# A change to a kernel

A Trainium2 kernel in Tile. Each change is traced through the code before it is run; then its result is given, and at the end why.

## The inputs

From the reference program:

~~~python
D_MODEL = 1024
BATCH = 1
SEQ = 512
DEPTH = 1
CONV_WIDTH = D_MODEL // 2
CONV_KERNEL = 31
N_HEADS = 8
HEAD_DIM = 64
ATT_WIDTH = N_HEADS * HEAD_DIM
N_BRANCH = 2
D_FF = -(-8 * D_MODEL // (3 * 256)) * 256
IN_COLS = 2 * CONV_WIDTH + 3 * ATT_WIDTH + N_BRANCH * D_MODEL
Q_BLOCK = 128
EPS = 1e-6
RET_HEADS = 8
RET_HEAD_DIM = 64
RET_WIDTH = RET_HEADS * RET_HEAD_DIM
RET_CHUNK = 128
MLA_HEADS = 8
MLA_NOPE_DIM = 64
MLA_ROPE_DIM = 32
MLA_V_DIM = 64
MLA_Q_RANK = 256
MLA_KV_RANK = 128
MLA_WIDTH = MLA_HEADS * MLA_V_DIM
MIX_WIDTH = RET_WIDTH + MLA_WIDTH
IN_WIDTH = 4 * RET_WIDTH + MLA_Q_RANK + MLA_KV_RANK + MLA_ROPE_DIM
D_FF_2 = 2816
CONV_WIDTH_2 = 3
ROPE_BASE = 10000.0
_drawn_inputs = setup_inputs
def setup_inputs(seed=0):
    out = dict(first_inputs(seed))
    for name, value in second_inputs(seed + 1).items():
        if name != "x":
            out[name + "_2"] = value
    return out
def setup_inputs(seed=0):
    import zlib
    import numpy as np
    out = dict(_drawn_inputs(seed))
    spreads = {}
    factors = {'pre_mix_g': 3.869,
     'post_mix_g': 3.693,
     'pre_ffn_g': 3.872,
     'post_ffn_g': 5.016,
     'conv_b': 4.258,
     'conv_ln_g': 6.907,
     'conv_ln_b': 7.653,
     'attn_norm_w_2': 3.933,
     'ret_gn_w_2': 8.0,
     'mla_q_norm_w_2': 8.0,
     'mla_kv_norm_w_2': 8.0,
     'ffn_norm_w_2': 13.995,
     'conv_b_2': 27.351,
     'final_norm_w_2': 8.355}
    for name, (base, spread) in spreads.items():
        noise = np.random.default_rng([zlib.crc32(name.encode()), seed]).standard_normal(out[name].shape)
        drawn = base * np.exp(spread * noise) if base else spread * noise
        out[name] = __import__('jax').numpy.asarray(drawn.astype(out[name].dtype))
    for name, factor in factors.items():
        out[name] = (out[name] * factor).astype(out[name].dtype)
    return out
~~~

## The kernel

This version passes the check below. Parts that the changes do not touch are left out, as marked.

~~~python
from contextlib import ExitStack
import numpy as np
import concourse.bass as bass
import concourse.tile as tile
from concourse import mybir
F32 = mybir.dt.float32
F32R = mybir.dt.float32r
BF16 = mybir.dt.bfloat16
I32 = mybir.dt.int32
AF = mybir.ActivationFunctionType
ALU = mybir.AluOpType
AX = mybir.AxisListType
PSUM = bass.MemoryType.PSUM
D = 1024
S = 512
KB = 8
NT = 4
NH = 8
DFF = 2816
NF = DFF // 128
TAPS = 31
EPS = 1e-6
NEG = -1e30
PI = float(np.float32(np.pi))
TWO_PI = 2.0 * np.pi
INV_FREQ = [float.fromhex(t) for t in """
# ... lines 27 to 35 left out
VEC = (
# ... lines 37 to 41 left out
VOFF = {}
NVEC = 0
# ... lines 44 to 46 left out
ROWS = ("post_mix_g", "ga1", "post_ffn_g", "ga2", "final_norm_w_2")
C_ID, C_STRICT, C_CAUSAL, C_KDEC, C_QDEC, C_FREQ = 0, 128, 256, 384, 416, 448
NCONST = 480
ORDER = (
# ... lines 51 to 54 left out
STICK_FILL = (
# ... lines 56 to 58 left out
WIN_OF = {"q": 8, "k": 12}
ORDER += [("win", 8), ("win", 12)]
for _f in STICK_FILL:
    ORDER += [(n, m) if n == "gate" else ("win", WIN_OF[n] + m) for n, m in _f]
for _p in range(4):
    ORDER += [("gate", 2 * _p), ("gate", 2 * _p + 1), ("cout", _p), ("aout", _p)]
# ... lines 65 to 69 left out
for _g in (1, 0, 2):
    ORDER += [("win2", 4 * _g + i) for i in range(4)]
ORDER += [("rg", 0), ("rg", 1), ("uq", 0), ("uq", 1), ("ukv", 0), ("rg", 2), ("rg", 3)]
ORDER += [("wo2", k) for k in range(8)]
for _m in range(NF):
    ORDER += [("up", _m), ("up", NF + _m)]
ORDER += [("down", k) for k in range(NF)]
AOFF = (0, 512, 896, 1152)
AGRP = ((0,), (1,), (2, 3))
NST = 2
def build(tc, nc, a, stop=None):
    stacks = []
    def pool(name, bufs=1, side="left", **kw):
        s = ExitStack()
        p = s.enter_context(tc.tile_pool(name=name, bufs=bufs, side=side, reuse_waits="tile", **kw))
        stacks.append(s)
        return p, s
    def close(*ss):
        for s in ss:
            s.close()
    def finish():
        for s in reversed(stacks):
            s.close()
    def dumpit(name, ap):
        if name in a:
            nc.sync.dma_start(out=a[name], in_=ap)
# ... lines 96 to 101 left out
    def pt():
        ps_t = psT.tile([128, 512], F32, tag="t", name="ps_t")
        return ps_t
    def pp():
        ps_p = psP.tile([128, 512], F32, tag="p", name="ps_p")
        return ps_p
    vec = const.tile([128, NVEC], F32)
    cst = const.tile([128, NCONST], F32)
    identb = const.tile([128, 128], BF16)
    strictb = const.tile([128, 128], BF16)
    causalb = const.tile([128, 128], BF16)
    ones = const.tile([128, 128], F32)
    mhalf = const.tile([128, 8], F32)
    eps1k = const.tile([128, 1], F32)
    zero = const.tile([128, 1], F32)
    halfpi = const.tile([128, 1], F32)
    cact = const.tile([128, 8], F32)
    adab1 = const.tile([128, 48], F32)
    modA = const.tile([128, 2, 8], F32)
    modB = const.tile([128, 2, 8], F32)
    an32 = const.tile([128, 16], F32)
    lat = const.tile([128, 3], F32)
    cos2 = const.tile([128, NT, 64], F32)
    sin2 = const.tile([128, NT, 64], F32)
    cosp = const.tile([128, NT, 32], F32)
    sinp = const.tile([128, NT, 32], F32)
    hh = hpool.tile([128, KB, S], F32R)
    hl = hpool.tile([128, KB, S], F32R)
    ident = cst[:, C_ID:C_ID + 128]
    def vcol(name, i):
        o = VOFF[name] + i
        return vec[:, o:o + 1]
    class W:
# ... lines 135 to 137 left out
        count = 0
        pool_lo = staticmethod(lambda n: True)
    def emit_slab():
        key = ORDER[W.nxt]
        W.nxt += 1
        src = a["w_" + key[0]][key[1]]
        n = src.shape[1]
        w_st = ring.tile([128, 1024], F32, tag="st", bufs=NST, name="w_st")
        w_hi = ring.tile([128, 1024], F32R, tag="hi", bufs=4, name="w_hi")
        w_lo = ring.tile([128, 1024], F32R, tag="lo", bufs=4, name="w_lo")
        nc.sync.dma_start(out=w_st[:, :n], in_=src)
        nc.scalar.copy(w_hi[:, :n], w_st[:, :n])
        W.count += 1
        lo_of(w_lo[:, :n], w_st[:, :n], w_hi[:, :n], nc.gpsimd if W.pool_lo(W.count) else nc.vector)
        W.ready[key] = (w_hi, w_lo)
    def prefetch(n):
        while W.nxt < min(len(ORDER), W.got + n):
            emit_slab()
    def slab(key, ahead=2):
        assert ORDER[W.got] == key, (ORDER[W.got], key)
        W.got += 1
        if W.nxt < W.got:
            emit_slab()
        prefetch(ahead)
        return W.ready.pop(key)
    def mm3(out, lh, ll, rh, rl, start, stop):
        nc.tensor.matmul(out=out, lhsT=lh, rhs=rh, start=start, stop=False)
        nc.tensor.matmul(out=out, lhsT=lh, rhs=rl, start=False, stop=False)
        nc.tensor.matmul(out=out, lhsT=ll, rhs=rh, start=False, stop=stop)
    def lo_of(out, src, hi, eng=None):
        (eng or nc.vector).tensor_tensor(out=out, in0=src, in1=hi.bitcast(F32), op=ALU.subtract)
    def mtile(ps, w, rh, rl, nk, width, c0=0, t0=0, t1=S):
        wh, wl = w
        for k in range(nk):
            c = k * width + c0
            mm3(
                ps[:, t0:t1], wh[:, c:c + 128], wl[:, c:c + 128],
                rh[:, k, t0:t1], rl[:, k, t0:t1], k == 0, k == nk - 1,
            )
    def transposes(ps, srcs):
        for j, s in enumerate(srcs):
            r = s.shape[1]
            nc.tensor.transpose(out=ps[:r, j * 128:(j + 1) * 128], in_=s, identity=ident)
    def rstd(ss0, ss1, n_eps):
        q = sm.tile([128, 1], F32, tag="q", name="q")
        if ss1 is None:
            nc.vector.tensor_tensor(out=q, in0=ss0, in1=n_eps, op=ALU.add)
        else:
            nc.vector.scalar_tensor_tensor(
                out=q, in0=ss0, scalar=ss1, in1=n_eps, op0=ALU.add, op1=ALU.add
            )
        r = sm.tile([128, 1], F32, tag="r", name="r")
        nc.gpsimd.tensor_tensor(out=r, in0=q, in1=mhalf[:, 0:1], op=ALU.pow)
        return r
    def sumsq(src, jp):
        ss = sm.tile([128, 1], F32, tag="ss", name="ss")
        junk = jp.tile([128, 1024], BF16, tag="junk", name="junk", bufs=1)
        n = src.shape[1]
        nc.scalar.activation(out=junk[:, :n], in_=src, func=AF.Square, accum_out=ss)
        return ss
    def norm_of(x_t, jp, xn):
        r = rstd(sumsq(x_t, jp), None, eps1k)
        nc.vector.tensor_scalar(out=xn, in0=x_t, scalar1=r, scalar2=None, op0=ALU.mult)
    def evac_h(ps, kb, t0, n, sc, bi, ep):
        dh = hh[:, kb, t0:t0 + n]
        dl = hl[:, kb, t0:t0 + n]
        if bi is None:
            nc.scalar.activation(out=dh, in_=ps, func=AF.Identity, scale=sc)
            nc.vector.scalar_tensor_tensor(
                out=dl, in0=ps, scalar=sc, in1=dh.bitcast(F32), op0=ALU.mult, op1=ALU.subtract
            )
        else:
            nc.scalar.activation(out=dh, in_=ps, func=AF.Identity, scale=sc, bias=bi)
            hf = ep.tile([128, 512], F32, tag="hf", name="hf", bufs=2)
            nc.vector.tensor_scalar(
                out=hf[:, :n], in0=ps, scalar1=sc, scalar2=bi, op0=ALU.mult, op1=ALU.add
            )
            lo_of(dl, hf[:, :n], dh, nc.gpsimd)
    def to_h(xns, t0, scale, bias, ep):
        n = len(xns) * 128
        for kb in range(KB):
            ps = pt()
            transposes(ps, [xn[:, kb * 128:(kb + 1) * 128] for xn in xns])
            evac_h(ps[:, :n], kb, t0, n, scale(kb), bias(kb) if bias else None, ep)
    def gemm_tok(keys, operand, ncols, resident, seg=1):
        halves = (ncols + 511) // 512
        w = ncols // halves
        banks = {}
        for tt in range(NT):
            for hf in range(halves):
                banks[tt, hf] = (pt if tt == 0 and halves == 2 else pp)()
        nk = len(keys)
        ws = {}
        def run(ks, tts, hfs=range(halves)):
            for kk in ks:
                wh, wl = ws[kk]
                for j in range(seg):
                    rh, rl = operand(kk * seg + j)
                    for tt in tts:
                        hs = slice(tt * 128, tt * 128 + 128)
                        for hf in hfs:
                            c = j * ncols + hf * w
                            mm3(
                                banks[tt, hf][:, :w], rh[:, hs], rl[:, hs], wh[:, c:c + w], wl[:, c:c + w],
                                kk == 0 and j == 0, kk == nk - 1 and j == seg - 1,
                            )
        for kk in range(nk - resident):
            ws[kk] = slab(keys[kk])
            run([kk], range(NT))
        tail = range(nk - resident, nk)
        for kk in tail:
            ws[kk] = slab(keys[kk], 2 if kk < nk - 1 else 0)
        for tt in range(NT):
            for hf in range(halves):
                run(tail, (tt,), (hf,))
            if tt == NT - 1:
                prefetch(2)
            yield tt, banks
    def h_operand(k):
        return hh[:, k, :], hl[:, k, :]
    def update(banks, tt, x_in, x_out, grow, bp):
        if grow is None:
            for hf in range(2):
                cs = slice(512 * hf, 512 * hf + 512)
                nc.vector.tensor_tensor(out=x_out[:, cs], in0=banks[tt, hf], in1=x_in[:, cs], op=ALU.add)
            return
        r = rstd(sumsq(banks[tt, 0], bp), sumsq(banks[tt, 1], bp), eps1k)
        for hf in range(2):
            cs = slice(512 * hf, 512 * hf + 512)
            y = bp.tile([128, 512], F32, tag="y", name="y", bufs=2)
            nc.vector.scalar_tensor_tensor(
                out=y, in0=banks[tt, hf], scalar=r, in1=grow[:, cs], op0=ALU.mult, op1=ALU.mult
            )
            (nc.vector if hf == 0 else nc.gpsimd).tensor_tensor(
                out=x_out[:, cs], in0=x_in[:, cs], in1=y, op=ALU.add
            )
    def boundary(gen, x_in, x_out, grow, scale, bias, bp, after=None):
        xns = []
        for tt, banks in gen:
# ... lines 277 to 280 left out
            xn = bp.tile([128, D], F32, tag="xn", name="xn", bufs=3)
# ... lines 282 to 286 left out
    class ADA:
        pool, tag, bufs = ring, "st", NST
    def ada_acc(chunk, ap_):
        accs = []
        for hf in range(2):
            ad = ADA.pool.tile([128, 4, 256], F32, tag=ADA.tag, bufs=ADA.bufs, name="ad")
            nc.sync.dma_start(out=ad, in_=a["ada"][chunk][:, 4 * hf:4 * hf + 4, :])
            accs.append((ad, ap_.tile([128, 256], F32, tag=f"acc{hf}", name="acc", bufs=1)))
        for b in range(4):
            for hf, (ad, acc) in enumerate(accs):
                sc = cact[:, 4 * hf + b:4 * hf + b + 1]
                if b == 0:
                    nc.vector.tensor_scalar(out=acc, in0=ad[:, b, :], scalar1=sc, scalar2=None, op0=ALU.mult)
                else:
                    nc.vector.scalar_tensor_tensor(
                        out=acc, in0=ad[:, b, :], scalar=sc, in1=acc, op0=ALU.mult, op1=ALU.add
# ... lines 303 to 321 left out
    def ga_row(i, grow, ap_, q, gp=None):
        cs = slice(q * 256, (q + 1) * 256)
        gr = (gp or ap_).tile([128, 2, 256], F32, tag="gr", name="gr", bufs=1)
        for j in range(2):
# ... lines 326 to 342 left out
    cacc = endp.tile([128, 4, S], F32)
    of = endp.tile([128, 4, S], F32)
    gat = endp.tile([128, 8, S], F32)
# ... lines 346 to 348 left out
    xs = xin.tile([128, NT, D], F32)
    pos = xin.tile([128, NT], I32)
    for tt in range(NT):
        (nc.scalar if tt % 2 else nc.sync).dma_start(out=xs[:, tt, :], in_=a["x"][tt * 128:(tt + 1) * 128, :])
    nc.gpsimd.dma_start(out=cst, in_=a["const"])
    nc.gpsimd.dma_start(out=pos, in_=a["positions"])
    nc.scalar.activation(out=cact, in_=vec[:, 0:8], func=AF.Silu)
    for _n in ("pre_mix_g", "pre_ffn_g"):
        _o = VOFF[_n]
# ... lines 358 to 378 left out
    def rotary():
        posf = xin.tile([128, NT], F32)
        ang = xin.tile([128, NT, 32], F32)
        rn = xin.tile([128, NT, 32], F32)
# ... lines 383 to 403 left out
        nc.vector.tensor_scalar(out=ang, in0=ang, scalar1=PI, scalar2=-PI, op0=ALU.min, op1=ALU.max)
        nc.scalar.activation(out=sin2[:, :, 32:64], in_=ang, func=AF.Sin)
        nc.scalar.activation(out=rn, in_=ang, func=AF.Abs)
        nc.scalar.activation(out=cos2[:, :, 0:32], in_=rn, func=AF.Sin, scale=-1.0, bias=halfpi)
        nc.vector.tensor_copy(cos2[:, :, 32:64], cos2[:, :, 0:32])
        nc.vector.tensor_scalar(
# ... lines 410 to 414 left out
        nc.vector.tensor_copy(sinp[:, :, 16:32], sin2[:, :, 32:64:2])
    glu_ps = [pp() for _ in range(6)]
    ADA.pool, ADA.tag, ADA.bufs = adp, "ad", 6
    for kb in range(KB):
        ada_cols(0, kb, "pre_mix_g", accp)
        ps = pt()
        transposes(ps, [xs[:, tt, kb * 128:(kb + 1) * 128] for tt in range(NT)])
        evac_h(ps, kb, 0, S, modA[:, 0, kb:kb + 1], modB[:, 0, kb:kb + 1], adp)
        wh, wl = slab(("glu", kb))
        for j in range(6):
            mm3(
                glu_ps[j], wh[:, j * 128:(j + 1) * 128], wl[:, j * 128:(j + 1) * 128],
                hh[:, kb, :], hl[:, kb, :], kb == 0, kb == KB - 1,
            )
    ADA.pool, ADA.tag, ADA.bufs = ring, "st", NST
    rotary()
    close(adp_s, xin_s)
    dumpit("d_h", hh.bitcast(F32))
    vpool, v_s = pool("vpool")
    v1 = vpool.tile([128, NT, NH, 128], F32R)
    cpool, c_s = pool("cpool")
    upad = cpool.tile([128, 4, TAPS - 1 + S], F32)
# ... lines 437 to 440 left out
    def glu_evac(m, val, gate):
        sg = etmp.tile([128, S], F32, tag="sg", name="sg")
        nc.scalar.activation(out=sg, in_=gate, func=AF.Sigmoid)
        nc.vector.tensor_tensor(out=upad[:, m, TAPS - 1:], in0=sg, in1=val, op=ALU.mult)
    def conv_all():
        for m0 in (0, 2):
            for j in range(TAPS):
                for m in (m0, m0 + 1):
                    if j == 0:
# ... lines 450 to 452 left out
                        )
                    else:
                        nc.vector.scalar_tensor_tensor(
                            out=cacc[:, m, :], in0=upad[:, m, j:j + S], scalar=vcol("conv_w", 4 * j + m),
                            in1=cacc[:, m, :], op0=ALU.mult, op1=ALU.add,
                        )
                if j % 3 == 2:
                    yield
        for tt in range(NT):
            ps = pt()
            transposes(ps, [cacc[:, m, tt * 128:(tt + 1) * 128] for m in range(4)])
            st = sm.tile([128, 6], F32, tag="bst", name="st")
            mv = sm.tile([128, 2], F32, tag="bmv", name="mv")
            nc.vector.bn_stats(out=st, in_=ps)
            nc.vector.bn_aggr(out=mv, in_=st)
            q = sm.tile([128, 1], F32, tag="q", name="q")
            nc.vector.tensor_scalar(out=q, in0=mv[:, 1:2], scalar1=EPS, scalar2=None, op0=ALU.add)
            r = sm.tile([128, 1], F32, tag="r", name="r")
            nc.gpsimd.tensor_tensor(out=r, in0=q, in1=mhalf[:, 0:1], op=ALU.pow)
            nc.vector.tensor_scalar(
                out=upad[:, tt, TAPS - 1:], in0=ps, scalar1=mv[:, 0:1], scalar2=r, op0=ALU.subtract, op1=ALU.mult
            )
            yield
        for m in range(4):
            ps = pt()
            transposes(ps, [upad[:, tt, TAPS - 1 + m * 128:TAPS - 1 + (m + 1) * 128] for tt in range(NT)])
            s = etmp.tile([128, S], F32, tag="sg", name="s")
            nc.scalar.activation(
                out=s, in_=ps, func=AF.Sigmoid, scale=vcol("conv_ln_g", m), bias=vcol("conv_ln_b", m)
            )
            nc.vector.tensor_scalar(
                out=cacc[:, m, :], in0=ps, scalar1=vcol("conv_ln_g", m), scalar2=vcol("conv_ln_b", m),
                op0=ALU.mult, op1=ALU.add,
            )
            nc.gpsimd.tensor_tensor(out=cacc[:, m, :], in0=cacc[:, m, :], in1=s, op=ALU.mult)
            yield
    for m in range(3):
        glu_evac(m, glu_ps[m], glu_ps[3 + m])
    val = pp()
    mtile(val, slab(("win", 3)), hh, hl, KB, 128)
    gate = pp()
    mtile(gate, slab(("win", 7)), hh, hl, KB, 128)
    glu_evac(3, val, gate)
    conv = conv_all()
    def step(g, n=1):
        for _ in range(n):
            next(g, None)
    def evac_v(ps, vt):
        src = (ps if len(ps.shape) == 3 else ps.rearrange("p (h e) -> p h e", e=64))
        nc.scalar.copy(vt[:, :, 0:64], src)
        lo_of(vt[:, :, 64:128], src, vt[:, :, 0:64])
    step(conv, 2)
    gen = gemm_tok([("v", i) for i in range(4)], h_operand, 512, 2, seg=2)
    for tt, vb in gen:
        evac_v(vb[tt, 0], v1[:, tt])
    def halves_of(b):
        return slice(64 * b, 64 * b + 64), slice(64 - 64 * b, 128 - 64 * b)
    def evac_stat(ps, p):
        t = []
        for b in range(2):
            st = p.tile([128, S], F32R, tag=f"st{b}", name=f"st{b}")
            o, z = halves_of(b)
            nc.scalar.copy(st[o], ps[o])
            lo_of(st[z], ps[o], st[o])
            t.append(st)
        return t
    def evac_mov(ps, p):
        t = []
        ml = p.tile([128, S], F32R, tag="ml", name="ml")
        for b in range(2):
            mt = p.tile([128, S], F32R, tag=f"mv{b}", name=f"mv{b}")
            o, z = halves_of(b)
            nc.scalar.copy(mt[o], ps[o])
            nc.scalar.copy(mt[z], ps[o])
            lo_of(ml[o], ps[o], mt[o])
            t.append(mt)
        return t, ml
    def a_tiles(p):
        ah, al = {}, {}
        for g, n in enumerate((512, 384, 384)):
            ah[g] = p.tile([128, n], F32R, tag=f"ah{g}", name="ah", bufs=2)
            al[g] = p.tile([128, n], F32R, tag=f"al{g}", name="al", bufs=2)
        return ah, al
    def a_slice(at, kb, c0, n):
        g = min(kb, 2)
        c = (256 if kb == 3 else 0) + c0
        return at[g][:, c:c + n]
    def a_transposes(blocks, p):
        ah, al = a_tiles(p)
        for g, grp in enumerate(AGRP):
            ps = pt()
            srcs = [blocks[i][:, kb * 128:(kb + 1) * 128] for kb in grp for i in range(kb, NT)]
            transposes(ps, srcs)
            n = 128 * len(srcs)
            nc.scalar.copy(ah[g][:, :n], ps[:, :n])
            lo_of(al[g][:, :n], ps[:, :n], ah[g][:, :n])
        return ah, al
    def av(vt, h, at, bank=pt):
        ps = bank()
        for kb in range(NT):
            n = S - kb * 128
            for j in range(2):
                nc.tensor.matmul(
                    out=ps[:, kb * 128:S], lhsT=vt(kb, h), rhs=a_slice(at[j], kb, 0, n),
                    start=(kb == 0 and j == 0), stop=(kb == NT - 1 and j == 1),
                )
        return ps
    def combine(ps, h, dst, p):
        o, z = halves_of(h % 2)
        part = p.tile([128, S], F32, tag="part", name="part", bufs=1)
        nc.scalar.copy(part[o], ps[z])
        nc.vector.tensor_tensor(out=dst[o], in0=ps[o], in1=part[o], op=ALU.add)
    def stick_head(h):
# ... lines 566 to 569 left out
        for i in range(NT):
            n = (i + 1) * 128
            qb = slice(i * 128, n)
            z = pp()
            nc.tensor.matmul(out=z[:, :n], lhsT=qs[b][:, qb], rhs=ks[b][:, :n], start=True, stop=False)
            nc.tensor.matmul(out=z[:, :n], lhsT=qs[b][o, qb], rhs=kl[o, :n], start=False, stop=False)
            nc.tensor.matmul(out=z[:, qb], lhsT=identb, rhs=strictb, start=False, stop=True)
            sp = apool.tile([128, n], F32, tag=f"sp{i}", name="sp")
            kp = apool.tile([128, S], F32, tag="kp", name="kp")
            nc.scalar.activation(out=kp[:, :n], in_=z[:, :n], func=AF.Sigmoid, scale=-0.125)
            nc.scalar.activation(out=sp, in_=z[:, :n], func=AF.Sigmoid, scale=0.125)
            nc.vector.tensor_tensor_scan(
                out=kp[:, :n][:, ::-1], data0=kp[:, :n][:, ::-1], data1=zero.broadcast_to([128, n]),
                initial=1.0, op0=ALU.mult, op1=ALU.add,
            )
            (nc.gpsimd if h < 6 else nc.vector).tensor_tensor(
                out=sp[:, 0:n - 1], in0=sp[:, 0:n - 1], in1=kp[:, 1:n], op=ALU.mult
            )
            blocks.append(sp)
        yield
        at = a_transposes(blocks, apool)
        yield
        combine(av(lambda kb, h: v1[:, kb, h, :], h, at), h, of[:, p, :], apool)
        yield
    def pipeline(heads, order, between):
        n = len(heads)
        for t in range(n + len(order) - 1):
            for s in order:
                if 0 <= t - s < n:
                    next(heads[t - s])
            between(t)
    def gate_tile(m):
        g = pp()
        mtile(g, slab(("gate", m)), hh, hl, KB, 128)
        return g
    qk = {}
    def qk_tile(n, p):
        ps = pp()
        mtile(ps, slab(("win", WIN_OF[n] + p)), hh, hl, KB, 128)
        if n == "q":
            qk[p] = (evac_stat(ps, qkp),)
        else:
            qk[p] += evac_mov(ps, qkp)
    def stick_between(t):
        for n, m in STICK_FILL[t] if t < len(STICK_FILL) else ():
            if n == "gate":
                g = gate_tile(m)
                nc.scalar.activation(out=gat[:, m - 8, :], in_=g, func=AF.Sigmoid)
            else:
                qk_tile(n, m)
            step(conv, 3)
        if t >= 5:
            ada_cols(1, t - 5, "pre_ffn_g", accp)
# ... lines 623 to 627 left out
    close(a_s, qk_s, e_s, c_s, v_s)
    W.pool_lo = lambda n: False
    mpool, m_s = pool("mpool", side="right")
    mh = mpool.tile([128, KB, S], F32R)
    ml_ = mpool.tile([128, KB, S], F32R)
    spl, spl_s = pool("spl")
    u2h = spl.tile([128, 4, S], F32R)
    u2l = spl.tile([128, 4, S], F32R)
    oh = spl.tile([128, 4, S], F32R)
    ol = spl.tile([128, 4, S], F32R)
    mtmp, mt_s = pool("mtmp", 4)
    grow_p, _gs = pool("growp", side="right")
    ADA.pool, ADA.tag, ADA.bufs = mtmp, "ad", 2
    grow1 = grow_p.tile([128, D], F32)
    for p in range(4):
        gs = []
        for j in range(2):
            g = gate_tile(2 * p + j)
            sg = endp.tile([128, S], F32, tag="sg", name="sg", bufs=2) if p == 0 else mtmp.tile(
                [128, S], F32, tag="sg", name="sg"
            )
            nc.scalar.activation(out=sg, in_=g, func=AF.Sigmoid)
            gs.append(sg)
        if p == 0:
            for m in range(4):
                nc.scalar.copy(u2h[:, m, :], cacc[:, m, :])
                lo_of(u2l[:, m, :], cacc[:, m, :], u2h[:, m, :])
                nc.scalar.copy(oh[:, m, :], of[:, m, :])
                lo_of(ol[:, m, :], of[:, m, :], oh[:, m, :])
        cw = slab(("cout", p))
        for j in range(2):
            yc = pp()
            mtile(yc, cw, u2h, u2l, 4, 256, c0=128 * j)
            nc.vector.tensor_tensor(out=gs[j], in0=gs[j], in1=yc, op=ALU.mult)
        aw = slab(("aout", p))
        for j in range(2):
            m = 2 * p + j
            ya = pp()
            mtile(ya, aw, oh, ol, 4, 256, c0=128 * j)
            nc.vector.tensor_tensor(out=gat[:, m, :], in0=gat[:, m, :], in1=ya, op=ALU.mult)
            nc.gpsimd.tensor_tensor(out=gs[j], in0=gs[j], in1=gat[:, m, :], op=ALU.add)
            nc.scalar.copy(mh[:, m, :], gs[j])
            lo_of(ml_[:, m, :], gs[j], mh[:, m, :])
        for kb in ((5, 6), (7,), (), ())[p]:
            ada_cols(1, kb, "pre_ffn_g", accp)
        for q in ((0,), (1, 2), (3,), ())[p]:
            ga_row(0, grow1, accp, q, mtmp)
    dumpit("d_m", mh.bitcast(F32))
    ADA.pool, ADA.tag, ADA.bufs = ring, "st", NST
    close(mt_s, spl_s, endp_s)
    xpool, x_s = pool("xp")
    x1 = xpool.tile([128, NT, D], F32)
    nc.sync.dma_start(out=x1, in_=a["x"].rearrange("(t p) d -> p t d", p=128))
    bp, bp_s = pool("bp1")
    gen = gemm_tok([("wo", k) for k in range(8)], lambda k: (mh[:, k, :], ml_[:, k, :]), D, 4)
    x1t = lambda tt: x1[:, tt, :]
    boundary(
        gen, x1t, x1t, grow1, lambda kb: modA[:, 1, kb:kb + 1], lambda kb: modB[:, 1, kb:kb + 1], bp
    )
    dumpit("d_x1", x1)
    dumpit("d_h2", hh.bitcast(F32))
    close(bp_s, _gs, m_s)
    if stop == "wo":
        return finish()
    def ffn_in(tag, evac, extra=None, split=None):
        first = []
        for m in range(2):
            first.append((pp(), slab((tag, m)), pp(), slab((tag, NF + m), 2 - m)))
        for t0 in (0, 256):
            for g, wg, u, wu in first:
                mtile(g, wg, hh, hl, KB, 128, 0, t0, t0 + 256)
                mtile(u, wu, hh, hl, KB, 128, 0, t0, t0 + 256)
        for m, (g, _, u, _) in enumerate(first):
            evac(m, g, u)
        for m in range(2, NF):
            if extra:
                extra(m)
            if m >= NF - 4:
                split(m - NF + 4)
            g = pp()
            mtile(g, slab((tag, m)), hh, hl, KB, 128)
            u = pp()
            mtile(u, slab((tag, NF + m)), hh, hl, KB, 128)
            evac(m, g, u)
    def g_operand(gf, gp):
        made = {}
        def get(k):
            if k not in made:
                gh = gp.tile([128, S], F32R, tag="gh", name="gh", bufs=6)
                gl = gp.tile([128, S], F32R, tag="gl", name="gl", bufs=6)
                nc.scalar.copy(gh, gf[:, k, :])
                lo_of(gl, gf[:, k, :], gh)
                made[k] = (gh, gl)
            return made[k]
        return get
    gpool, g_s = pool("gpool")
    gf = gpool.tile([128, NF, S], F32)
    grow2 = gpool.tile([128, D], F32)
    g1 = g_operand(gf, gpool)
    ftmp, f_s = pool("ftmp", 2)
    def evac1(m, g, u):
        sg = ftmp.tile([128, S], F32, tag="sg", name="sg")
        nc.scalar.activation(out=sg, in_=g, func=AF.Silu)
        nc.vector.tensor_tensor(out=gf[:, m, :], in0=sg, in1=u, op=ALU.mult)
    ad2, ad2_s = pool("ad2")
    ffn_in("fin", evac1, lambda m: ga_row(1, grow2, ad2, m // 4 - 1) if m in (4, 8, 12, 16) else None, g1)
    close(ad2_s, f_s)
    bp, bp_s = pool("bp2")
    gen = gemm_tok([("fout", k) for k in range(NF)], g1, D, 4)
    x2d = nc.dram_tensor("x2_spill", [S, D], F32, kind="Internal").ap()
    def spill(tt, xo):
        nc.gpsimd.dma_start(out=x2d[tt * 128:(tt + 1) * 128, :], in_=xo)
    boundary(gen, x1t, x1t, grow2, lambda kb: an32[:, kb:kb + 1], None, bp, after=spill)
    dumpit("d_x2", x1)
    close(bp_s, g_s, x_s)
# ... lines 743 to 745 left out
    kpe = lp.tile([128, NT, 1, 32], F32)
    of2 = lp.tile([128, 4, S], F32)
    rgt = lp.tile([128, 4, S], F32)
    vv, vv_s = pool("vv", 3, side="right")
    rp, rp_s = pool("rp", side="right")
    def v_quad():
        v_q = vv.tile([128, NT, 4, 128], F32R, tag="v", name="v_q")
        return v_q
    v3 = [v_quad() for _ in range(2)]
    cTh = rp.tile([128, 3, S], F32R)
    cTl = rp.tile([128, 3, S], F32R)
    rt, rt_s = pool("rt", 2, side="right")
    rqk, rqk_s = pool("rqk", side="right")
    rq = rqk.tile([128, NT, 512], F32)
    rk = rqk.tile([128, NT, 512], F32)
    def rope(dst, src, tc_, ts_, n, half, p, add_eng):
        sw = p.tile([128, n, 2 * half], F32, tag=f"sw{n * half}", name="sw", bufs=2)
        d2 = 2 * half
        nc.vector.tensor_tensor(
            out=sw[:, :, 0:half], in0=src[:, :, half:d2], in1=ts_[:, None, 0:half].broadcast_to([128, n, half]),
            op=ALU.mult,
        )
        nc.vector.tensor_tensor(
            out=sw[:, :, half:d2], in0=src[:, :, 0:half], in1=ts_[:, None, half:d2].broadcast_to([128, n, half]),
            op=ALU.mult,
        )
        nc.vector.tensor_tensor(
            out=dst, in0=src, in1=tc_[:, None, :].broadcast_to([128, n, d2]), op=ALU.mult
        )
        add_eng.tensor_tensor(out=dst, in0=dst, in1=sw, op=ALU.add)
    cp, cp_s = pool("cp")
    cT = cp.tile([128, NT, 384], F32)
    epsq = cp.tile([128, 2], F32)
# ... lines 779 to 789 left out
    def win2_group(gi):
        return gemm_tok([("win2", 4 * gi + i) for i in range(4)], h_operand, 512, 2, seg=2)
    def tok_rope(gen, dst):
        for tt, banks in gen:
            src = banks[tt, 0].rearrange("p (h e) -> p h e", e=64)
            rope(
                dst[:, tt, :].rearrange("p (h e) -> p h e", e=64), src, cos2[:, tt], sin2[:, tt], NH, 32, cp,
                nc.gpsimd,
            )
    tok_rope(win2_group(1), rk)
    for kb in range(3):
        ps = pt()
        transposes(ps, [cT[:, tt, kb * 128:(kb + 1) * 128] for tt in range(NT)])
        sc = lat[:, kb:kb + 1]
        nc.scalar.activation(out=cTh[:, kb, :], in_=ps, func=AF.Identity, scale=sc)
        nc.vector.scalar_tensor_tensor(
            out=cTl[:, kb, :], in0=ps, scalar=sc, in1=cTh[:, kb, :].bitcast(F32), op0=ALU.mult, op1=ALU.subtract
# ... lines 807 to 809 left out
    def ret_stack(p):
        ps = pt()
        transposes(ps, [rk[:, tt, p * 128:(p + 1) * 128] for tt in range(NT)])
        ks = evac_stat(ps, rt)
        ps = pt()
        transposes(ps, [rq[:, tt, p * 128:(p + 1) * 128] for tt in range(NT)])
        rstk[p] = (ks,) + evac_mov(ps, rt)
    gen = win2_group(2)
    def evac_v3(t):
        tt, banks = t
        for j in range(2):
            evac_v(banks[tt, 0][:, 256 * j:256 * j + 256], v3[j][:, tt])
    evac_v3(next(gen))
    ret_stack(0)
    for t in gen:
        evac_v3(t)
    dumpit("d_rq", rq)
    close(cp_s)
    gn, gn_s = pool("gn", 1)
    def ret_head(h):
        p, b = divmod(h, 2)
        o, _ = halves_of(b)
        ks, qs, ql = rstk[p]
        ah, al = a_tiles(rt)
        for kb in range(NT):
            n = S - kb * 128
            js = slice(kb * 128, (kb + 1) * 128)
            z = pp()
            nc.tensor.matmul(out=z[:, :n], lhsT=ks[b][:, js], rhs=qs[b][:, kb * 128:], start=True, stop=False)
            nc.tensor.matmul(out=z[:, :n], lhsT=ks[b][o, js], rhs=ql[o, kb * 128:], start=False, stop=True)
            sc = cst[:, C_KDEC + kb * 8 + h:C_KDEC + kb * 8 + h + 1]
            dh = a_slice(ah, kb, 0, n)
            dl = a_slice(al, kb, 0, n)
            nc.scalar.activation(out=dh, in_=z[:, :n], func=AF.Identity, scale=sc)
            nc.vector.scalar_tensor_tensor(
                out=dl, in0=z[:, :n], scalar=sc, in1=dh.bitcast(F32), op0=ALU.mult, op1=ALU.subtract
            )
            for d in (dh, dl):
                nc.gpsimd.affine_select(
                    out=d[:, 0:128], in_=d[:, 0:128], pattern=[[1, 128]], compare_op=ALU.is_ge, fill=0.0,
                    base=0, channel_multiplier=-1,
                )
        yield
        combine(av(lambda kb, h: v3[h // 4][:, kb, h % 4, :], h, (ah, al)), h, of2[:, p, :], rt)
        yield
    def group_norm(p):
        ps = pt()
        transposes(ps, [of2[:, p, tt * 128:(tt + 1) * 128] for tt in range(NT)])
        src = ps.rearrange("p (g e) -> p g e", e=64)
        mu = sm.tile([128, 8], F32, tag="mu", name="mu", bufs=2)
        nc.vector.tensor_reduce(out=mu, in_=src, axis=AX.X, op=ALU.add)
        nc.vector.tensor_scalar(out=mu, in0=mu, scalar1=1.0 / 64.0, scalar2=None, op0=ALU.mult)
        xc = gn.tile([128, 8, 64], F32, tag="xc", name="xc")
        nc.vector.tensor_tensor(out=xc, in0=src, in1=mu[:, :, None].broadcast_to([128, 8, 64]), op=ALU.subtract)
        sq = gn.tile([128, 8, 64], F32, tag="sq", name="sq")
        nc.scalar.activation(out=sq, in_=xc, func=AF.Square)
        va = sm.tile([128, 8], F32, tag="va", name="va", bufs=2)
        nc.vector.tensor_reduce(out=va, in_=sq, axis=AX.X, op=ALU.add)
        qd = cst[:, C_QDEC + 8 * p:C_QDEC + 8 * p + 8]
        nc.vector.tensor_tensor(out=va, in0=va, in1=qd, op=ALU.mult)
        nc.vector.tensor_tensor(out=va, in0=va, in1=qd, op=ALU.mult)
        nc.vector.tensor_scalar(out=va, in0=va, scalar1=1.0 / 64.0, scalar2=EPS, op0=ALU.mult, op1=ALU.add)
        rs = sm.tile([128, 8], F32, tag="rs", name="rs", bufs=2)
        nc.gpsimd.tensor_tensor(out=rs, in0=va, in1=mhalf, op=ALU.pow)
        nc.vector.tensor_tensor(out=rs, in0=rs, in1=qd, op=ALU.mult)
        nc.vector.tensor_tensor(out=xc, in0=xc, in1=rs[:, :, None].broadcast_to([128, 8, 64]), op=ALU.mult)
        yield
        ps = pt()
        transposes(ps, [xc[:, 2 * tt:2 * tt + 2, :].rearrange("p g e -> p (g e)") for tt in range(NT)])
        nc.vector.scalar_tensor_tensor(
            out=rgt[:, p, :], in0=ps, scalar=vcol("ret_gn_w_2", p), in1=rgt[:, p, :], op0=ALU.mult, op1=ALU.mult
        )
    def rg_tile(m):
        g = pp()
        mtile(g, slab(("rg", m)), hh, hl, KB, 128)
        nc.scalar.activation(out=rgt[:, m, :], in_=g, func=AF.Silu)
    lat_ = {}
    def open_latent():
        close(rqk_s)
        mla, lat_["mla_s"] = pool("mla")
        lat_["q"] = mla.tile([128, NT, NH, 96], F32, name="qtok")
        lat_["k"] = mla.tile([128, NT, NH, 96], F32, name="ktok")
        lat_["v"] = [v_quad() for _ in range(2)]
        lat_["mtp"], lat_["mtp_s"] = pool("mtp", 2)
    def latent_tile(tt):
        qtok, ktok, v2, mtp = (lat_[n] for n in ("q", "k", "v", "mtp"))
        if tt == 0:
            lat_["uq"] = [slab(("uq", 0), 1), slab(("uq", 1), 1)]
            lat_["uk"] = slab(("ukv", 0), 1)
        uq, uk = lat_["uq"], lat_["uk"]
        hs = slice(tt * 128, (tt + 1) * 128)
        nc.gpsimd.tensor_copy(ktok[:, tt, :, 64:96], kpe[:, tt].broadcast_to([128, NH, 32]))
        for hf in range(2):
            ps = pp()
            cs = slice(384 * hf, 384 * hf + 384)
            for k in range(2):
                mm3(ps[:, :384], cTh[:, k, hs], cTl[:, k, hs], uq[k][0][:, cs], uq[k][1][:, cs], k == 0, k == 1)
            src = ps[:, :384].rearrange("p (h e) -> p h e", e=96)
            dst = qtok[:, tt, 4 * hf:4 * hf + 4, :]
            nc.scalar.copy(dst[:, :, 0:64], src[:, :, 0:64])
            rope(dst[:, :, 64:96], src[:, :, 64:96], cosp[:, tt], sinp[:, tt], 4, 16, mtp, nc.gpsimd)
            ps = pp()
            cs = slice(512 * hf, 512 * hf + 512)
            mm3(ps, cTh[:, 2, hs], cTl[:, 2, hs], uk[0][:, cs], uk[1][:, cs], True, True)
            src = ps.rearrange("p (h e) -> p h e", e=128)
            nc.scalar.copy(ktok[:, tt, 4 * hf:4 * hf + 4, 0:64], src[:, :, 0:64])
            evac_v(src[:, :, 64:128], v2[hf][:, tt])
    gns = [group_norm(p) for p in range(4)]
    NORM_AT = ((4, 6), (6, 8), (9, 11), (11, 13))
    def norm_between(t):
        for g, at in zip(gns, NORM_AT):
            if t in at:
                next(g, None)
    def ret_between(t):
        if t % 2 == 0 and t // 2 + 1 < 4:
            ret_stack(t // 2 + 1)
        if t in (1, 3):
            rg_tile(t // 2)
        if t == 4:
            open_latent()
        if t >= 5:
            latent_tile(t - 5)
        norm_between(t)
    pipeline([ret_head(h) for h in range(NH)], (1, 0), ret_between)
    close(rt_s, rp_s)
    qtok, ktok, v2, mla_s = (lat_[n] for n in ("q", "k", "v", "mla_s"))
    close(lat_["mtp_s"])
    mt, mt_s = pool("mt", 2)
    def mla_head(h):
        tr = []
        for j, src in enumerate((qtok, ktok)):
            ps = pp()
            transposes(ps, [src[:, tt, h, :] for tt in range(NT)])
            th = mt.tile([128, S], F32R, tag=f"th{j}", name="th")
            tl = mt.tile([128, S], F32R, tag=f"tl{j}", name="tl")
            nc.scalar.copy(th[:96], ps[:96])
            lo_of(tl[:96], ps[:96], th[:96])
            tr += [th, tl]
        qh, ql, kh, kl = tr
        yield
        blocks = []
        for i in range(NT):
            n = (i + 1) * 128
            qb = slice(i * 128, n)
            z = pp()
            mm3(z[:, :n], qh[:96, qb], ql[:96, qb], kh[:96, :n], kl[:96, :n], True, False)
            nc.tensor.matmul(out=z[:, qb], lhsT=identb, rhs=causalb, start=False, stop=True)
            nm = sm.tile([128, 1], F32, tag="nm", name="nm")
            nc.vector.tensor_reduce(out=nm, in_=z[:, :n], axis=AX.X, op=ALU.max, negate=True)
            sp = mt.tile([128, n], F32, tag=f"sp{i}", name="sp")
            l = sm.tile([128, 1], F32, tag="l", name="l")
            nc.scalar.activation(out=sp, in_=z[:, :n], func=AF.Exp, bias=nm, accum_out=l)
            rl = sm.tile([128, 1], F32, tag="rl", name="rl")
            nc.vector.reciprocal(out=rl, in_=l)
            nc.gpsimd.tensor_tensor(out=sp, in0=sp, in1=rl.broadcast_to([128, n]), op=ALU.mult)
            blocks.append(sp)
        yield
        at = a_transposes(blocks, mt)
        yield
        p = h // 2
        if h % 2 == 0:
            opair[p] = mt.tile([128, S], F32, tag="op", name="opr", bufs=2)
        combine(av(lambda kb, h: v2[h // 4][:, kb, h % 4, :], h, at, pp), h, opair[p], mt)
        if h % 2 == 1:
            nc.scalar.copy(hh[:, 4 + p, :], opair[p])
            lo_of(hl[:, 4 + p, :], opair[p], hh[:, 4 + p, :])
        yield
    opair = {}
    MLA_ORDER = (3, 1, 0, 2)
    def mla_between(t):
        if t < 2:
            rg_tile(2 + t)
        norm_between(t + 9)
        if t >= 3 and t < 7:
            p = t - 3
            nc.scalar.copy(hh[:, p, :], rgt[:, p, :])
            lo_of(hl[:, p, :], rgt[:, p, :], hh[:, p, :], nc.gpsimd)
    pipeline([mla_head(h) for h in range(NH)], MLA_ORDER, mla_between)
    dumpit("d_ret", hh[:, 0:4, :].bitcast(F32))
    dumpit("d_mla", hh[:, 4:8, :].bitcast(F32))
    close(mt_s, mla_s, gn_s, lp_s, vv_s)
    x3p, x3_s = pool("x3p")
    x3 = x3p.tile([128, NT, D], F32)
    nc.gpsimd.dma_start(out=x3, in_=x2d.rearrange("(t p) d -> p t d", p=128))
    x3t = lambda tt: x3[:, tt, :]
    bp, bp_s = pool("bp3")
    gen = gemm_tok([("wo2", k) for k in range(8)], h_operand, D, 4)
    boundary(gen, x3t, x3t, None, lambda kb: an32[:, 8 + kb:9 + kb], None, bp)
    dumpit("d_x3", x3)
    close(bp_s)
    if stop == "x3":
        return finish()
    gpool, g_s = pool("gpool2")
    gf = gpool.tile([128, NF, S], F32)
    fnw = gpool.tile([128, D], F32)
    nc.gpsimd.dma_start(out=fnw, in_=a["rows"][4:5, :].broadcast_to([128, D]))
    nc.gpsimd.tensor_scalar(out=fnw, in0=fnw, scalar1=32.0, scalar2=0.0, op0=ALU.mult, op1=ALU.add)
    g2 = g_operand(gf, gpool)
    ftmp, f_s = pool("ftmp2", 2)
    def evac2(m, g, u):
        cs = []
        for j, ps in enumerate((g, u)):
            f = NF * j + m
            c = ftmp.tile([128, S], F32, tag=f"c{j}", name="c")
            nc.scalar.activation(
                out=c, in_=ps, func=AF.Identity, scale=vcol("conv_w_2", 2 * 2 * NF + f), bias=vcol("conv_b_2", f)
            )
            for t in (1, 0):
                d = 2 - t
                nc.vector.scalar_tensor_tensor(
                    out=c[:, d:], in0=ps[:, 0:S - d], scalar=vcol("conv_w_2", t * 2 * NF + f), in1=c[:, d:],
                    op0=ALU.mult, op1=ALU.add,
                )
            cs.append(c)
        sg = ftmp.tile([128, S], F32, tag="sg", name="sg")
        nc.scalar.activation(out=sg, in_=cs[0], func=AF.Silu)
        nc.vector.tensor_tensor(out=gf[:, m, :], in0=sg, in1=cs[1], op=ALU.mult)
    ffn_in("up", evac2, None, g2)
    close(f_s)
    bp, bp_s = pool("bp4")
    gen = gemm_tok([("down", k) for k in range(NF)], g2, D, 4)
    for tt, banks in gen:
        x_t = x3[:, tt, :]
        ss = []
        for hf in range(2):
            cs = slice(512 * hf, 512 * hf + 512)
            nc.vector.tensor_tensor(out=x_t[:, cs], in0=banks[tt, hf], in1=x_t[:, cs], op=ALU.add)
            ss.append(sumsq(x_t[:, cs], bp))
        r = rstd(ss[0], ss[1], eps1k)
        ot = bp.tile([128, D], F32, tag="ot", name="ot", bufs=2)
        for hf in range(2):
            cs = slice(512 * hf, 512 * hf + 512)
            nc.vector.scalar_tensor_tensor(
                out=ot[:, cs], in0=x_t[:, cs], scalar=r, in1=fnw[:, cs], op0=ALU.mult, op1=ALU.mult
            )
            (nc.sync if hf else nc.scalar).dma_start(out=a["out"][tt * 128:(tt + 1) * 128, cs], in_=ot[:, cs])
    finish()
def _slab_t(w, tiles):
    k, n = w.shape
    w4 = w.reshape(k // 128, 128, n // 128, 128)
    return np.ascontiguousarray(w4.transpose(2, 1, 0, 3)[tiles]).reshape(len(tiles), 128, k)
def _slab_k(w, seg):
    k, n = w.shape
    return np.ascontiguousarray(w.reshape(k // (128 * seg), seg, 128, n).transpose(0, 2, 1, 3)).reshape(
        k // (128 * seg), 128, seg * n
    )
def _cols(v):
    v = np.asarray(v)
    return np.ascontiguousarray(v.reshape(-1, 128).T)
# ... lines 1059 to 1116 left out
def kernel(**inputs):
# ... lines 1118 to 1122 left out
    for n, v in arrays.items():
        aps[n] = nc.dram_tensor("in_" + n, v.shape, mybir.dt.from_np(v.dtype), kind="ExternalInput").ap()
    aps["out"] = nc.dram_tensor("out_0", (S, D), F32, kind="ExternalOutput").ap()
# ... lines 1126 to 1130 left out
~~~

## The check

Each version is built for the chip and then run in the instruction-level simulator with its race detector on. The run must end, and the outputs must be finite and agree with the reference within bounds. A version can fail by a data race, a semaphore race, a deadlock, NaN or inf, wrong values, a read of memory that it has not written, or a refusal by the build. The simulator fills memory that was never written with NaN and refuses most reads of bytes that still belong to an earlier tile. Tile gives a tile its slot at its first write; tiles of one tag take their slots in the order in which the code first writes them, while other ready work may be reordered; a deadlock over slots is found when the kernel is built.

## Change 1, to the kernel above

~~~diff
--- before.py
+++ after.py
@@ -879,10 +879,16 @@
         nc.vector.scalar_tensor_tensor(
             out=rgt[:, p, :], in0=ps, scalar=vcol("ret_gn_w_2", p), in1=rgt[:, p, :], op0=ALU.mult, op1=ALU.mult
         )
-    def rg_tile(m):
-        g = pp()
-        mtile(g, slab(("rg", m)), hh, hl, KB, 128)
-        nc.scalar.activation(out=rgt[:, m, :], in_=g, func=AF.Silu)
+    def rg_tiles():
+        for m in range(4):
+            w = slab(("rg", m))
+            for t0 in (0, 256):
+                g = pp()
+                ts = slice(t0, t0 + 256)
+                mtile(g, w, hh, hl, KB, 128, 0, t0, t0 + 256)
+                nc.scalar.activation(out=rgt[:, m, ts], in_=g[:, ts], func=AF.Silu)
+                yield
+    rg = rg_tiles()
     lat_ = {}
     def open_latent():
         close(rqk_s)
@@ -923,8 +929,8 @@
     def ret_between(t):
         if t % 2 == 0 and t // 2 + 1 < 4:
             ret_stack(t // 2 + 1)
-        if t in (1, 3):
-            rg_tile(t // 2)
+        if t < 4:
+            step(rg)
         if t == 4:
             open_latent()
         if t >= 5:
@@ -967,23 +973,18 @@
         at = a_transposes(blocks, mt)
         yield
         p = h // 2
-        if h % 2 == 0:
-            opair[p] = mt.tile([128, S], F32, tag="op", name="opr", bufs=2)
-        combine(av(lambda kb, h: v2[h // 4][:, kb, h % 4, :], h, at, pp), h, opair[p], mt)
-        if h % 2 == 1:
-            nc.scalar.copy(hh[:, 4 + p, :], opair[p])
-            lo_of(hl[:, 4 + p, :], opair[p], hh[:, 4 + p, :])
+        combine(av(lambda kb, h: v2[h // 4][:, kb, h % 4, :], h, at, pp), h, of2[:, p, :], mt)
         yield
-    opair = {}
-    MLA_ORDER = (3, 1, 0, 2)
+    MLA_ORDER = (0, 1, 3, 2)
     def mla_between(t):
-        if t < 2:
-            rg_tile(2 + t)
+        if t < 8 and t % 2 == 0:
+            step(rg)
         norm_between(t + 9)
-        if t >= 3 and t < 7:
-            p = t - 3
-            nc.scalar.copy(hh[:, p, :], rgt[:, p, :])
-            lo_of(hl[:, p, :], rgt[:, p, :], hh[:, p, :], nc.gpsimd)
+        if t >= 8:
+            for p in ((0, 1), (2, 3), (4, 5, 6, 7))[t - 8]:
+                src = rgt[:, p, :] if p < 4 else of2[:, p - 4, :]
+                nc.scalar.copy(hh[:, p, :], src)
+                lo_of(hl[:, p, :], src, hh[:, p, :], nc.gpsimd if p % 2 else nc.vector)
     pipeline([mla_head(h) for h in range(NH)], MLA_ORDER, mla_between)
     dumpit("d_ret", hh[:, 0:4, :].bitcast(F32))
     dumpit("d_mla", hh[:, 4:8, :].bitcast(F32))
~~~

### Trace

**Step 1. The hunks, in the diff's order.**
- `rg_tile(m)` becomes the generator `rg_tiles()`. Each trip covers 256 columns of one `m`, takes one `pp()` bank, writes `rgt[:, m, ts]`, then yields. The slab `w` lives across two trips (ring tags "hi" and "lo", 4 slots each).
- `ret_between`: `rg_tile(t // 2)` at t = 1, 3 becomes `step(rg)` at t = 0..3.
- `mla_head`: `opair` (tag "op") goes; `combine` writes `of2[:, p, :]`. The copies into `hh`/`hl` blocks 4..7 leave the head.
- `MLA_ORDER` changes from (3, 1, 0, 2) to (0, 1, 3, 2).
- `mla_between`: `rg_tile(2 + t)` at t < 2 becomes `step(rg)` at t = 0, 2, 4, 6. All copies into `hh`/`hl` move to t = 8, 9, 10.

**Step 2. One trip of `rg_tiles`.** `mtile(g, w, hh, hl, KB, 128, 0, t0, t0 + 256)` writes `ps[:, t0:t1]`, with start at k == 0 and stop at k == 7. The activation reads `g[:, ts]`, the same 256 columns, all written. Each half has its own `pp()` tile, so no second accumulation group opens in that bank. The Trainium skill's PSUM page says a first matmul clears the written bits of the whole bank, which does no harm with one group per bank. ScalarE may read PSUM and write SBUF. `step` is defined earlier and uses `next(g, None)`. The trip is legal.

**Step 3. Can holding `w` over two trips block the ring?** Number the slabs from rg0 = 0: rg1 = 1, uq0 = 2, uq1 = 3, ukv0 = 4, rg2 = 5, rg3 = 6, wo2_0 = 7, wo2_1 = 8. With 4 slots, a slab waits for the readers of the slab four earlier.
- ukv0 needs rg0, last read at ret t = 1; it is emitted at t = 5.
- rg2 needs rg1, last read at t = 3; it is emitted when `slab(("ukv", 0), 1)` prefetches at t = 5.
- rg3 and wo2_0 need uq0 and uq1, last read in `latent_tile(3)` at ret t = 8; they come at mla t = 0.
- wo2_1 needs ukv0, and comes at mla t = 4.

Every release comes from code issued before the emit, so there is no cycle. The key order rg0, rg1, uq, ukv, rg2, rg3 also satisfies the assert in `slab`.

**Step 4. Does `MLA_ORDER` break a tag?** At trip t the order is head t stage 0, head t-1 stage 1, head t-3 stage 3, head t-2 stage 2. The pool has 2 slots per tag, except `part`, which has 1.
- `th0`: head t takes head t-2's slot, whose last read was stage 1 at trip t-1.
- `sp{i}`: head t-1 takes head t-3's slot, whose last read was stage 2 at trip t-1.
- `ah`: head t-2 takes head t-4's slot, read at trip t-1.

On trip 0 only stage 0 of head 0 runs; on trip 5 heads 5, 4, 2, 3; on trip 10 only stage 3 of head 7. Each head has four yields and gets four `next` calls. The order is sound.

**Step 5. Is `of2` free when the MLA heads write it?** Head h reaches stage 3 at trip h + 3, so plane p is first written at trip 2p + 3: planes 0..3 at trips 3, 5, 7, 9. Its old contents are read by the first half of `group_norm(p)`, at counts 4, 6, 9, 11, that is ret t = 4, ret t = 6, mla t = 0, mla t = 2. All of those reads are issued earlier, and Tile then orders the write after them. The copy of planes 0..3 at t = 10 follows head 7's `combine` in the same trip, since `between(t)` runs after the stages. It closes.

**Step 6. Are `hh` and `hl` still needed when overwritten?** The last `rg` trip reads them at mla t = 6, and the first overwrite is at t = 8. `pipeline` runs t = 0..10, so the index t - 8 takes 0, 1, 2 and covers all eight blocks. The GpSimd `lo_of` operands are all in SBUF. Nothing wrong here.

**Step 7. Is `rgt` complete when `group_norm` reads it?** Run the generator by hand:

| call | writes |
|---|---|
| ret t = 0, 1 | m = 0, columns 0:256, 256:512 |
| ret t = 2, 3 | m = 1, both halves |
| mla t = 0, 2 | m = 2, both halves |
| mla t = 4, 6 | m = 3, both halves |

The second half of `group_norm(p)` runs `out=rgt[:, p, :], in0=ps, ..., in1=rgt[:, p, :]` over all 512 columns, at counts `NORM_AT[p][1]` = 6, 8, 11, 13.
- p = 0, ret t = 6: complete since t = 1.
- p = 1, ret t = 8: complete since t = 3.
- p = 2, mla t = 2: `step(rg)` stands before `norm_between(t + 9)`, so the second half is issued just before. Complete, with no trip to spare.
- p = 3, mla t = 4 (4 + 9 = 13): `step(rg)` in that trip writes only `rgt[:, 3, 0:256]`. Columns 256:512 are written at mla t = 6, two trips later.

**Step 8. Does anything else fill those columns?** In the printed lines `rgt = lp.tile([128, 4, S], F32)` is written only by the Silu activation and by `group_norm`, which itself reads first. Lines 743 to 745 and 779 to 789 are left out and are not guessed at. Tile cannot repair the order: in program order the read precedes the write, so the later Silu is made to wait for the read. The read at mla t = 4 therefore takes 256 columns per partition that no one has written in this tile. The pool `lp` opens after `close(bp_s, g_s, x_s)`, in a space where large tiles have lived, so the bytes are either an earlier tile's or never written.

**Step 9. What would follow if the read went through?** At t = 6 the Silu would overwrite `rgt[:, 3, 256:512]`, losing the normalised factor. The values copied at t = 9 would be finite but wrong. That comes after the bad read.

**Step 10. Weighing.** The ring, the tags, `of2` and `hh` hold. The fault in step 7 is fixed by program order and so is met on every schedule. First met is the read of `rgt[:, 3, 256:512]` by `group_norm(3)` before its gate exists; NaN or wrong values would only come behind it. The forecast is a failure by reading unwritten or stale bytes.

Verdict before the run: it reads memory that it has not written, or goes out of bounds (chance of passing: 3 in 100).

### Result

The version read memory that it had not written, or went out of bounds.

~~~text
RuntimeError: Attempt to read data for sbuf tensor rgt_6155 (id: 902) accessed memory that's potentially conflicting with
  - x1_3109 (line 679, 
~~~

## Trying a fix

Step 7 found it: at mla t = 4, count 13, `group_norm(3)` reads `rgt` with columns 256:512 of plane 3 still unwritten. `rgt_6155` is that tile; `x1_3109` (line 679) likely owned the bytes before, as step 8 expected. The message is cut there.

~~~diff
--- before.py
+++ after.py
@@ -922,5 +922,5 @@
             evac_v(src[:, :, 64:128], v2[hf][:, tt])
     gns = [group_norm(p) for p in range(4)]
-    NORM_AT = ((4, 6), (6, 8), (9, 11), (11, 13))
+    NORM_AT = ((4, 6), (6, 8), (9, 11), (11, 15))
     def norm_between(t):
         for g, at in zip(gns, NORM_AT):
~~~

Count 15 is mla t = 6, where `step(rg)` writes the last half before `norm_between` reads plane 3; the copy at t = 9 follows. The other planes were already complete. `xc` stays live two trips longer, but no later `group_norm` needs its slot, and no space is added. The ring keeps its order. What remains is a second fault hidden behind the first read, in the new head order or the reuse of `of2`, which the trace's steps 4 and 5 make unlikely. Chance of passing: 90 in 100.

The patched version passed the check.

The run confirms the cause: one changed tuple, moving the second half of `group_norm(3)` to mla t = 6, lets the check pass; the patched version was not run on a chip. The patch cures the fault, since `step(rg)` stands before `norm_between` in that trip. It gives up two trips between that half and the copy at t = 9. The other three planes need no mend.

## Why change 1 failed

The rule is Tile's: it keeps the program order of accesses to the same bytes, so a read written before its producer gets older bytes. It decides here because the split gate is spread over later trips while `NORM_AT` was left as it stood.

In the passing kernel `rg_tile(2 + t)` wrote the whole of plane 3 at t = 1, count 10, ahead of its reader. A chip would be harmed too (not run): the product with stale data would be overwritten by the Silu at mla t = 6, so `rgt[:, 3, 256:512]` would reach the copy at t = 9 without the normalised factor.

The trace in hindsight. Step 7 decided it, by setting the call table against `NORM_AT`. The recount agrees on the slab order in step 3, the slot reuse in step 4, the plane trips in step 5 and the copies at t = 8, 9, 10 in step 6.

Step 8 left open whether the bytes were "an earlier tile's or never written"; the message points to an earlier tile, `x1`. The placing of `lp` rested on left-out lines, and that conflict fits it. The patched version changes one tuple of `NORM_AT`, and its pass supports the closings on the ring, the tags, `of2` and `hh`.

To carry over. When a producer is split or moved to later trips, tabulate which call writes which bytes and compare that with the place in program order, within a trip too, at which each consumer reads them, including consumers scheduled by an untouched table such as `NORM_AT`.
